# A change to a kernel

A Trainium2 kernel in raw Bass. Each change is traced through the code before it is run; then its result is given, and at the end why.

## The inputs

From the reference program:

~~~python
D_MODEL = 2048
BATCH = 1
SEQ = 256
DEPTH = 1
CHUNK = 64
D_BRANCH = D_MODEL // 2
HEAD_DIM = 64
RWKV_HEADS = D_BRANCH // HEAD_DIM
ATTN_HEADS = D_BRANCH // HEAD_DIM
LORA_DECAY = 64
LORA_ICLR = 64
DECAY_SCALE = 0.606531
PAST_CHUNKS = 8
PAST = PAST_CHUNKS * CHUNK
BAND = (PAST_CHUNKS + 1) * CHUNK
REL_CLIP = 256
N_BRANCH = 2
NORM_EPS = 1e-6
GN_EPS = 64e-5
IN_SIZES = (D_BRANCH,) * 8 + (D_MODEL,) * 2
D_IN = sum(IN_SIZES)
_first_inputs = first_inputs
_narrow_inputs = first_inputs
N_HEADS = 16
HEAD_DIM_2 = 128
N_KV_HEADS = 4
KV_REP = N_HEADS // N_KV_HEADS
D_ATTN = N_HEADS * HEAD_DIM_2
D_KV = N_KV_HEADS * HEAD_DIM_2
IDX_HEADS = 8
IDX_DIM = 64
TOPK_MAX = 256
Q_BLOCK = 128
SGU_CHUNK = 128
SGU_GROUPS = 16
D_SGU = D_MODEL
SGU_GROUP_DIM = D_SGU // SGU_GROUPS
D_FF = 4 * D_MODEL
REL_BUCKETS = 32
REL_MAX_DIST = 128
EPS = 1e-6
N_BRANCHES = 2
_first_inputs_2 = second_inputs
_narrow_inputs_2 = second_inputs
MIX_WIDTH = D_MODEL
POOL_WIDTH = MIX_WIDTH // 2
def setup_inputs(seed=0):
    out = dict(first_inputs(seed))
    for name, value in second_inputs(seed + 1).items():
        if name != "x":
            out[name + "_2"] = value
    for name, value in third_inputs(seed + 2).items():
        if name != "x":
            out[name + "_3"] = value
    return out
def setup_inputs(seed=0):
    import zlib
    import numpy as np
    out = dict(_drawn_inputs(seed))
    spreads = {}
    factors = {'rel_bias_2': 8.0,
     'norm1_g_2': 8.0,
     'sgu_ln_g_2': 8.0,
     'sgu_ln_b_2': 8.0,
     'sgu_b_2': 8.0,
     'norm2_g_2': 5.285}
    for name, (base, spread) in spreads.items():
        noise = np.random.default_rng([zlib.crc32(name.encode()), seed]).standard_normal(out[name].shape)
        drawn = base * np.exp(spread * noise) if base else spread * noise
        out[name] = __import__('jax').numpy.asarray(drawn.astype(out[name].dtype))
    for name, factor in factors.items():
        out[name] = (out[name] * factor).astype(out[name].dtype)
    return out
~~~

## The kernel

This version passes the check below. Parts that the changes do not touch are left out, as marked.

~~~python
from contextlib import ExitStack
import math
import numpy as np
import concourse.bass as bass
from concourse import mybir
F32 = mybir.dt.float32
I32 = mybir.dt.int32
F32R = mybir.dt.float32r
ALU = mybir.AluOpType
ACT = mybir.ActivationFunctionType
AX = mybir.AxisListType.X
P = 128
TOK = 256
D = 2048
DB = 1024
DC = D // P
BC = DB // P
# ... lines 18 to 60 left out
    def did(self, v, ins):
        self.n += 1
        ins.then_inc(self.stepped, 1)
        v.wait_ge(self.stepped, self.n)
# ... lines 65 to 77 left out
    def did(self, ins, step):
        assert self.steps[self.at % len(self.steps)] == step, (step, self.steps[self.at % len(self.steps)])
        self.at += 1
        ins.then_inc(self.s, 1)
    def value(self, step, i=0):
        return i * len(self.steps) + self.steps.index(step) + 1
    def wait(self, eng, step, i=0):
        eng.wait_ge(self.s, self.value(step, i))
def build_kernel(nc, I, out_dram):
    ctx = ExitStack()
    with ctx:
# ... lines 89 to 98 left out
        with nc.sbuf_tensor("high", [P, HIGHN], F32) as high:
# ... lines 100 to 107 left out
        ident = sb("ident", [P, P])
# ... lines 109 to 112 left out
        sp_ = ctx.enter_context(nc.psum_tensor("sidep", [P, 4, 512], F32))
# ... lines 114 to 142 left out
        S, order = {}, []
# ... lines 144 to 225 left out
        eye2 = consts[:, 768:832]
# ... lines 227 to 234 left out
        filled, made, turned, copied, masks_made = (sem(x) for x in ("filled", "made", "turned", "copied", "masks_made"))
# ... lines 236 to 257 left out
        def start_pool(pool):
            yield 0
            pool.memset(prow, 0.0).then_inc(filled, 1)
            pool.memset(ident[:, :], 0.0).then_inc(filled, 1)
# ... lines 262 to 264 left out
            pool.affine_select(out=ident[:, :], in_=ident[:, :], compare_op=ALU.not_equal, fill=1.0,
# ... lines 266 to 290 left out
            for q in range(2):
                half = slice(64 * q, 64 * q + 64)
                keep(mask_su[half, 0:64], -1, [[1, 64]], -1)
                keep(mask_su[half, 64:128], 0, [[1, 64]], -1)
                keep(eye2[half, :], 0, [[1, 64]], -1, ALU.is_equal)
# ... lines 296 to 306 left out
        def start_tensor(pe):
# ... lines 308 to 310 left out
            pe.transpose(sp_[:, 3, 0:16], prow[0:16, 0, :], ident[0:16, 0:16]).then_inc(turned, 1)
            for g in range(8):
# ... lines 313 to 316 left out
                for c in range(2):
                    for t in range(2):
                        m = pe.transpose(sp_[:, g % 3, c * TOK + t * P:c * TOK + t * P + P],
                                         xrow[:, t, (2 * g + c) * P:(2 * g + c + 1) * P], ident[:, :])
                m.then_inc(turned, 1)
# ... lines 322 to 326 left out
            for t in range(3):
                m = pe.transpose(sp_[:, 3, t * P:(t + 1) * P], prow[:, t, :], ident[:, :])
            m.then_inc(turned, 1)
        def spread(pe, bank, columns, after):
            pe.wait_ge(n_rooted, after)
            for t in range(columns):
                m = pe.matmul(sp_[:, bank, t * P:(t + 1) * P], root[:, t:t + 1].to_broadcast([P, P]), ident[:, :],
                              start=True, stop=True, skip_group_check=True)
            return m
        def start_scalar(act):
            yield 0
            for g in range(8):
                act.wait_ge(copied, g + 2)
                for c in range(2 * g, 2 * g + 2):
                    m = act.activation(x_parts[:, c, 0, :], xt[:, c, :], ACT.Copy, scale=par("pre", c))
# ... lines 342 to 351 left out
        def start_vector(v):
            yield 0
            v.wait_ge(turned, 1)
            v.tensor_copy(prm[:, 0:16], sp_[:, 3, 0:16]).then_inc(copied, 1)
            for g in range(9):
                if g < 8:
                    v.wait_ge(turned, g + 2)
# ... lines 359 to 374 left out
            v.wait_ge(turned, 10)
# ... lines 376 to 392 left out
        class Rms:
# ... lines 394 to 411 left out
            def square(self, act, b, src, gain=None):
# ... lines 413 to 415 left out
                m = act.activation(to[0].rearrange("p (c t) -> p c t", t=TOK), src, ACT.Square)
                if self.sets == 2:
                    for c in range(self.chunks):
                        m = act.activation(to[1][:, c * TOK:(c + 1) * TOK], src[:, c, :], ACT.Square, scale=gain(c))
# ... lines 420 to 498 left out
        class Split:
            def __init__(self, src, c0, ready, free, scale=1.0, to=x_parts):
                self.src, self.c0, self.ready, self.free, self.scale, self.to = src, c0, ready, free, scale, to
                self.n = src.shape[1]
                self.xs0 = counts["xs"]
                counts["xs"] += self.n // 4
            def scalar(self, act):
                for g in range(self.n // 4):
# ... lines 507 to 510 left out
                    act.activation(self.to[:, self.c0 + 4 * g:self.c0 + 4 * g + 4, 0, :], self.src[:, 4 * g:4 * g + 4, :],
                                   ACT.Copy, scale=self.scale).then_inc(x_high_split, 1)
            def vector(self, v):
                for g in range(self.n // 4):
# ... lines 515 to 517 left out
                    v.scalar_tensor_tensor(self.to[:, c:c + 4, 1, :], self.src[:, 4 * g:4 * g + 4, :], self.scale,
# ... lines 519 to 526 left out
        hidden, before = high[:, 14336:14592], high[:, 14592:14849]
# ... lines 528 to 565 left out
        def lora_tensor(pe):
# ... lines 567 to 569 left out
            for c in range(DC):
                yield 17 + c
                pe.matmul(sp_[:, 2, 0:TOK], lw[:, c, :], xt[:, c, :], start=(c == 0), stop=(c == DC - 1), skip_group_check=True)
                mm = pe.matmul(sp_[:, 3, 0:TOK], lm[:, c, :], xt[:, c, :], start=(c == 0), stop=(c == DC - 1), skip_group_check=True)
            mm.then_inc(lora_hidden, 1)
            yield 37
            pe.wait_ge(lora_shifted, 3)
            for g in range(4):
# ... lines 578 to 580 left out
                for k in range(2):
                    mm = pe.matmul(sp_[:, 3, k * TOK:(k + 1) * TOK],
                                   a2s[64:128, (2 * g + k) * P:(2 * g + k + 1) * P], hidden[64:128, :],
                                   start=True, stop=True, skip_group_check=True)
                mm.then_inc(lora_projected, 1)
# ... lines 586 to 597 left out
        r_, k_, v_ = (area(high, 8192 + 2048 * n, BC) for n in range(3))
        class Attention1:
            DV = ["q_staged", "scored0", "max0", "max0b", "scored1", "max1", "max1b",
                  "rec0", "prob0", "rec1", "prob1", "gated"]
            AC = ["k_staged", "v_staged", "v_turned", "e0", "e0b", "e1", "e1b", "pt0", "pt1"]
            PE = ["v_tok", "s0", "s1", "turned0", "o0", "turned1", "o1"]
            def __init__(self, th, mem, base, v_tok):
# ... lines 605 to 613 left out
                self.dv, self.ac, self.pe_ = (Steps(sem(f"att1_{n}_{th}"), s) for n, s in (("vector", self.DV), ("scalar", self.AC), ("tensor", self.PE)))
# ... lines 615 to 656 left out
            def scalar(self, act):
                dv, ac, pe_, sc, small = self.dv, self.ac, self.pe_, self.sc, self.small
                for i in range(4):
# ... lines 660 to 662 left out
                    ac.did(act.activation(self.k_st[:, ::-1], k1[:, j, :], ACT.Copy), "k_staged")
                    ac.did(act.activation(self.v_st[:, ::-1], v1[:, j, :], ACT.Copy), "v_staged")
                    yield t0 + 2
                    pe_.wait(act, "v_tok", i)
                    ac.did(act.activation(self.v_tok, self.y[:, 0:256].rearrange("p (t c) -> p t c", t=2), ACT.Copy), "v_turned")
# ... lines 668 to 674 left out
                    for hh in range(2):
                        yield t0 + 7 + 2 * hh
                        pe_.wait(act, f"turned{hh}", i)
                        if hh:
                            pe_.wait(act, "o0", i)
                        ac.did(act.activation(self.p_t, self.y[:, 0:384], ACT.Copy), f"pt{hh}")
            def tensor(self, pe):
                dv, ac, pe_, sc = self.dv, self.ac, self.pe_, self.sc
                x, y, p_t, v_tok = self.x, self.y, self.p_t, self.v_tok
                for i in range(4):
                    j, t0 = 2 * i + self.th, 12 * i
                    yield t0 + 1
                    ac.wait(pe, "v_staged", i)
                    for t in range(2):
                        m = pe.transpose(y[:, t * P:(t + 1) * P], self.v_st[:, t * P:(t + 1) * P], ident[:, :])
                    pe_.did(m, "v_tok")
                    for hh in range(2):
                        hs = slice(64 * hh, 64 * hh + 64)
                        if hh:
                            yield t0 + 3
                            dv.wait(pe, "scored0", i)
                        pe.matmul(x[:, 0:128], q1[hs, j, 0:128], self.k_st[hs, 128:256], start=True, stop=True, skip_group_check=True)
                        pe_.did(pe.matmul(x[:, 128:384], q1[hs, j, 128:256], self.k_st[hs, :], start=True, stop=True, skip_group_check=True), f"s{hh}")
                    for hh in range(2):
                        hs = slice(64 * hh, 64 * hh + 64)
                        yield t0 + 6 + 2 * hh
                        dv.wait(pe, f"prob{hh}", i)
                        if hh:
                            ac.wait(pe, "pt0", i)
                        else:
                            ac.wait(pe, "v_turned", i)
                        for n in range(3):
                            m = pe.transpose(y[:, n * P:(n + 1) * P], sc[:, hh, n * P:(n + 1) * P], ident[:, :])
                        pe_.did(m, f"turned{hh}")
                        yield t0 + 8 + 2 * hh
                        ac.wait(pe, f"pt{hh}", i)
                        if hh == 0:
                            dv.wait(pe, "scored1", i)
                        pe.matmul(x[hs, 0:128], v_tok[:, 1, hs], p_t[:, 0:128], start=True, stop=True, skip_group_check=True)
                        pe.matmul(x[hs, 128:256], v_tok[:, 0, hs], p_t[:, 128:256], start=True, stop=False, skip_group_check=True)
                        pe_.did(pe.matmul(x[hs, 128:256], v_tok[:, 1, hs], p_t[:, 256:384], start=False, stop=True, skip_group_check=True), f"o{hh}")
            def thread(self, start, pace):
                threads.append(Thread(f"att1_{self.th}", start, pace, sync=self.sync, gpsimd=self.gpsimd, vector=self.vector,
                                      scalar=self.scalar, tensor=self.tensor))
        rwkv_eight = smalls[:, 40:48], smalls[:, 56:64], smalls[:, 64:72], smalls[:, 72:80]
# ... lines 720 to 727 stand in the diff
            PO = ["a_scaled", "kmod", "r_scaled", "rk"] + [f"al{l}" for l in range(1, 6)] + ["bonus_v"]
            AC = ["decay", "p_in", "p_ex", "p_inv", "p_chunk", "tok_vb", "tok_k", "bonus"]
            AC += [f"y{l}" for l in range(1, 6)] + [f"w{c}" for c in range(4)] + ["y_out", "y_squared"]
            PE = ["decay_logits", "cumulated", "ab", "ak", "tok_vb", "tok_k", "bonus", "n0"]
            for l in range(1, 6):
                PE += [f"y{l}", f"xx{l}"]
            for c in range(4):
                PE += [f"w{c}", f"sa{c}"] + ([f"st{c}"] if c < 3 else [])
            PE += ["o", "mean", "var", "var_spread"]
            TICKS = 66
            FIRST = 8
            def __init__(self, th, take, more):
                self.th = th
                self.kn, self.sqr = more(256), more(256)
                b = take
                c4 = lambda x: x.rearrange("p (c t) -> p c t", c=4)
                early = b(768)
                self.sg = early[:, 0:256].rearrange("p (t c) -> p t c", t=2)
                self.p_in, self.p_ex = early[:, 256:512], early[:, 512:768]
                self.tok = early.rearrange("p (g c n) -> p g c n", g=3, c=4)
                mid = b(1024)
                self.p_inv, self.kmod, self.tmp = (mid[:, 256 * n:256 * n + 256] for n in (0, 2, 3))
                self.al = mid[:, 0:512].rearrange("p (u c s) -> p u c s", u=2, c=4)
                self.xx = mid[:, 512:1024].rearrange("p (u c s) -> p u c s", u=2, c=4)
                yb = b(256)
                self.yb = c4(yb)
                self.w0b, self.stp, self.states = yb[:, 0:64], yb[:, 64:128], (yb[:, 128:192], yb[:, 192:256])
                self.bonus = b(256)
                rk = b(256)
                self.rk, self.sa = rk, c4(rk)
                self.zrb = b(512).rearrange("p (c g t) -> p c g t", c=4, g=2)
                self.b_t, self.k_t = b(256), b(256)
                self.y, self.ysq = self.b_t, self.k_t
                self.ab, self.ak = c4(b(512)), c4(b(512))
                self.pc = smalls[:, 32 + 4 * th:36 + 4 * th]
                self.nrm = smalls[:, 40 + 4 * th:44 + 4 * th]
                self.inv = smalls[:, 56 + 4 * th:60 + 4 * th]
                self.x, self.yk = sp_[:, 2 * th, :], sp_[:, 2 * th + 1, :]
                self.pair = sp_[:, 2 * th:2 * th + 2, :].rearrange("p b t -> p (b t)")[:, 256:768].rearrange("p (u c s) -> p u c s", u=2, c=4)
                self.dv, self.ac, self.pe_, self.po = (Steps(sem(f"rwkv_{n}_{th}"), s) for n, s in (
                    ("vector", self.DV), ("scalar", self.AC), ("tensor", self.PE), ("pool", self.PO)))
                self.dk = Steps(sem(f"rwkv_norm_vector_{th}"), ["kk", "kk_squared", "norm_copied", "kk_normed"])
                self.pk = Steps(sem(f"rwkv_norm_tensor_{th}"), ["kk_norm", "norm_spread"])
            def gpsimd(self, pool):
                dv, ac, pe_, po = self.dv, self.ac, self.pe_, self.po
                for i in range(4):
                    j, t0 = 2 * i + self.th, self.FIRST + self.TICKS * i
# ... lines 775 to 787 left out
                    for l in range(1, 6):
                        yield t0 + 10 + 4 * (l - 1)
                        if l == 1:
                            dv.wait(pool, "ab", i)
                        else:
                            pe_.wait(pool, "n0" if l == 2 else f"y{l - 2}", i)
                        po.did(pool.tensor_tensor(self.al[:, l % 2], self.ab[:, :, 0:64],
                                                  level[:, l, :].rearrange("p (o t) -> p o t", o=1).to_broadcast([P, 4, 64]), ALU.mult), f"al{l}")
                    yield t0 + 40
                    ac.wait(pool, "bonus", i)
                    po.did(pool.tensor_tensor(self.bonus, self.bonus, v_[:, j, :], ALU.mult), "bonus_v")
            def vector(self, v):
# ... lines 800 to 803 left out
                eye4, m4 = over4(eye2, 64), over4(mask_su, 128)
                def squares(i):
                    k = k_[:, 2 * i + self.th, :]
                    if i:
                        dv.wait(v, "b_hat", i - 1)
# ... lines 809 to 818 left out
                        norm_roots.wait(v, "rooted", i)
                        norm_roots.did(v.tensor_scalar(rwkv_eight[1], rwkv_eight[1], 1e12, None, ALU.min), "inverted")
                def normed(i):
                    self.pk.wait(v, "norm_spread", i)
                    self.dk.did(v.tensor_tensor(self.kn, x[:, 256:512], self.kn, ALU.mult), "kk_normed")
                    self.dk.wait(v, "kk_normed", i)
                for i in range(4):
                    j, t0 = 2 * i + self.th, self.FIRST + self.TICKS * i
                    pr = lambda name: par(name, j)
                    if i == 0:
                        yield 0
                        v.wait_ge(mixed, 36)
                        v.wait_ge(masks_made, MASKS)
                        v.wait_ge(lora_activated, 9)
                        squares(0)
                        yield 2
                        roots(0)
                        yield 6
                        normed(0)
                    yield t0 + 2
                    ac.wait(v, "decay", i)
                    sg = self.sg.rearrange("p t c -> p (t c)")
                    dv.did(v.tensor_scalar(sg, sg, 0.5, 0.5, ALU.mult, ALU.add), "sigmoid")
                    yield t0 + 4
                    if i:
                        dv.wait(v, "xx5", i - 1)
                    dv.did(v.tensor_tensor(self.tmp, self.kn, aT[:, j, :], ALU.mult), "kka")
                    yield t0 + 6
                    ac.wait(v, "p_inv", i)
                    dv.did(v.tensor_tensor(self.zrb[:, :, 1, :], c4(r_[:, j, :]), c4(self.p_in), ALU.mult), "r_hat")
                    dv.did(v.scalar_tensor_tensor(self.zrb[:, :, 0, :], c4(self.kn), -1.0, c4(self.p_ex), ALU.mult, ALU.mult), "z_hat")
                    dv.wait(v, "kka", i)
                    dv.did(v.tensor_tensor(self.b_t, self.tmp, self.p_inv, ALU.mult), "b_hat")
                    po.wait(v, "kmod", i)
                    dv.did(v.tensor_tensor(self.k_t, self.kmod, self.p_inv, ALU.mult), "k_hat")
                    yield t0 + 9
                    pe_.wait(v, "ab", i)
                    dv.did(v.tensor_tensor(self.ab, c4(y), m4, ALU.mult), "ab")
                    dv.wait(v, "ab", i)
# ... lines 858 to 863 stand in the diff
                    for l in range(1, 6):
                        t = t0 + 14 + 4 * (l - 1)
                        yield t + 3
                        pe_.wait(v, f"xx{l}", i)
                        dv.wait(v, f"xx{l - 1}" if l > 1 else "x0", i)
                        if l < 5:
                            dv.did(v.tensor_tensor(self.xx, self.pair, self.xx, ALU.add), f"xx{l}")
                        else:
                            dv.did(v.tensor_tensor(self.xx[:, 0], c4(x[:, 256:512]), self.xx[:, 0], ALU.add), "xx5")
                    for c in range(4):
                        t = t0 + 34 + 6 * c
                        yield t + 3
                        pe_.wait(v, f"sa{c}", i)
                        dv.did(v.tensor_copy(self.sa[:, c, :], y[:, 0:64]), f"sa{c}")
                        if c == 0 and i < 3:
                            yield t + 4
                            squares(i + 1)
                        if c == 1 and i < 3:
                            roots(i + 1)
                        yield t + 5
                        if c == 0:
                            pe_.wait(v, "st0", i)
                            dv.did(v.tensor_scalar(self.states[0], x[:, 64:128], self.pc[:, 0:1], None, ALU.mult), "st0")
                        elif c < 3:
                            pe_.wait(v, f"st{c}", i)
                            dv.did(v.tensor_tensor(self.stp, x[:, 64:128], self.states[(c - 1) % 2], ALU.add), f"st_sum{c}")
                            dv.wait(v, f"st_sum{c}", i)
                            dv.did(v.tensor_scalar(self.states[c % 2], self.stp, self.pc[:, c:c + 1], None, ALU.mult), f"st{c}")
                        if c == 2 and i < 3:
                            normed(i + 1)
                    yield t0 + 59
                    pe_.wait(v, "mean", i)
                    dv.did(v.scalar_tensor_tensor(self.y, x[:, 0:256], -1.0 / 64, self.y, ALU.mult, ALU.add), "y_centred")
                    yield t0 + 62
                    pe_.wait(v, "var", i)
                    dv.did(v.tensor_scalar(self.nrm, x[:, 256:260], 1.0 / 64, 64e-5, ALU.mult, ALU.add), "variance")
                    if self.th == 1:
                        for rw in rwkv:
                            rw.dv.wait(v, "variance", i)
                        deviation_roots.did(rwkv_root.run(v, *rwkv_eight), "inverted")
                    yield t0 + 66
                    pe_.wait(v, "var_spread", i)
                    dv.did(v.tensor_tensor(self.y, y[:, 0:256], self.y, ALU.mult), "y_normed")
                    dv.wait(v, "y_normed", i)
                    dv.did(v.tensor_scalar(self.y, self.y, pr("ln_g"), pr("ln_b"), ALU.mult, ALU.add), "y_scaled")
                    po.wait(v, "bonus_v", i)
                    dv.wait(v, "y_scaled", i)
                    dv.did(v.tensor_tensor(v_[:, j, :], self.y, self.bonus, ALU.add), "y_bonus")
                    dv.wait(v, "y_bonus", i)
            def scalar(self, act):
                dv, ac, pe_ = self.dv, self.ac, self.pe_
                x, y = self.x, self.yk
                th = lambda a: a.rearrange("p (h t) -> p h t", h=2)
                for i in range(4):
                    t0 = self.FIRST + self.TICKS * i
                    yield t0 + 1
                    pe_.wait(act, "decay_logits", i)
                    ac.did(act.activation(self.sg, x[:, 0:256].rearrange("p (t c) -> p t c", t=2), ACT.Tanh, scale=0.5), "decay")
                    yield t0 + 4
                    pe_.wait(act, "cumulated", i)
                    cum = x.rearrange("p (h g t) -> p h g t", h=2, g=2)
                    ac.did(act.activation(th(self.p_in), cum[:, :, 0, :], ACT.Exp, bias=centre[:, 0:1], scale=-DECAY), "p_in")
                    ac.did(act.activation(th(self.p_ex), cum[:, :, 1, :], ACT.Exp, bias=centre[:, 0:1], scale=-DECAY), "p_ex")
                    ac.did(act.activation(th(self.p_inv), cum[:, :, 0, :], ACT.Exp, bias=centre[:, 1:2], scale=DECAY), "p_inv")
                    ac.did(act.activation(self.pc.rearrange("p (h c) -> p h c", h=2), cum[:, :, 0, 63:128:64], ACT.Exp, scale=-DECAY), "p_chunk")
# ... lines 929 to 937 stand in the diff
                        pe_.wait(act, f"y{l}", i)
                        ac.did(act.activation(self.yb, x[:, 0:256].rearrange("p (c s) -> p c s", c=4), ACT.Copy), f"y{l}")
                    for c in range(4):
                        yield t0 + 35 + 6 * c
                        pe_.wait(act, f"w{c}", i)
                        ac.did(act.activation(self.w0b, x[:, 0:64], ACT.Copy), f"w{c}")
                    yield t0 + 57
                    pe_.wait(act, "o", i)
                    ac.did(act.activation(self.y, y[:, 256:512], ACT.Copy), "y_out")
                    yield t0 + 60
                    dv.wait(act, "y_centred", i)
                    ac.did(act.activation(self.ysq, self.y, ACT.Square), "y_squared")
            def tensor(self, pe):
                dv, ac, pe_, po = self.dv, self.ac, self.pe_, self.po
                x, y = self.x, self.yk
                HS = [slice(0, 64), slice(64, 128)]
                ACROSS = [(HS[0], HS[1]), (HS[1], HS[0])]
                def mm(out, lhs, rhs, start=True, stop=True):
                    return pe.matmul(out, lhs, rhs, start=start, stop=stop, skip_group_check=True)
                def spread(to):
                    for t in range(2):
                        for h, s in enumerate(HS):
                            m = mm(to[s, t * P:(t + 1) * P], self.inv[:, 2 * t + h:2 * t + h + 1].to_broadcast([P, 64]), ident[:, :])
                    return m
                def norms(i):
                    self.dk.wait(pe, "kk_squared", i)
                    for t in range(2):
                        m = mm(x[:, 128 + 2 * t:130 + 2 * t], self.sqr[:, t * P:(t + 1) * P], headpair)
                    self.pk.did(m, "kk_norm")
                def norm_spread(i):
                    norm_roots.wait(pe, "inverted", i)
                    self.pk.did(spread(x[:, 256:512]), "norm_spread")
                for i in range(4):
                    j, t0 = 2 * i + self.th, self.FIRST + self.TICKS * i
                    if i == 0:
                        yield 1
                        norms(0)
                        yield 4
                        norm_spread(0)
                    yield t0
                    if i:
                        dv.wait(pe, "variance", i - 1)
                    else:
                        self.dk.wait(pe, "kk_normed", 0)
                    for t in range(2):
                        m = mm(x[:, t * P:(t + 1) * P], t1[0:65, t * P:(t + 1) * P], w2p[0:65, j * P:(j + 1) * P])
                    pe_.did(m, "decay_logits")
                    yield t0 + 3
                    dv.wait(pe, "sigmoid", i)
                    for t in range(2):
                        m = mm(x[:, t * 256:(t + 1) * 256], self.sg[:, t, :], tri)
                    pe_.did(m, "cumulated")
                    yield t0 + 8
                    dv.wait(pe, "b_hat", i)
                    for c in range(4):
                        for s in HS:
                            m = mm(y[s, c * 128:(c + 1) * 128], self.b_t[s, c * 64:(c + 1) * 64], self.zrb[s, c].rearrange("p g t -> p (g t)"))
                    pe_.did(m, "ab")
                    dv.wait(pe, "k_hat", i)
                    ac.wait(pe, "p_chunk", i)
                    for c in range(4):
                        for s in HS:
                            m = mm(x[s, c * 128:(c + 1) * 128], self.k_t[s, c * 64:(c + 1) * 64], self.zrb[s, c].rearrange("p g t -> p (g t)"))
# ... lines 1001 to 1022 stand in the diff
                            mm(y[s, c * 64:(c + 1) * 64], self.al[s, 0, c, :], eye2[s, :])
                        for s, o in ACROSS:
                            m = mm(x[o, 256 + c * 64:256 + (c + 1) * 64], eye2[s, :], self.al[s, 0, c, :])
                    pe_.did(m, "n0")
                    for l in range(1, 6):
                        t = t0 + 14 + 4 * (l - 1)
                        yield t
                        if l == 1:
                            ac.wait(pe, "bonus", i)
                        po.wait(pe, f"al{l}", i)
                        dv.wait(pe, "x0" if l == 1 else f"xx{l - 1}", i)
                        for c in range(4):
                            for s, o in ACROSS:
                                m = mm(x[o, c * 64:(c + 1) * 64], self.al[s, l % 2, c, :], self.xx[s, 1, c, :])
                        pe_.did(m, f"y{l}")
                        yield t + 2
                        ac.wait(pe, f"y{l}", i)
                        for c in range(4):
                            if l < 5:
                                for s, o in ACROSS:
                                    mm(y[s, c * 64:(c + 1) * 64], self.xx[o, 0, c, :], self.yb[o, c, :])
                            for s, o in ACROSS:
                                m = mm(x[o, 256 + c * 64:256 + (c + 1) * 64], self.yb[o, c, :], self.xx[o, 0, c, :])
                        pe_.did(m, f"xx{l}")
                    for c in range(4):
                        t = t0 + 34 + 6 * c
                        yield t
                        dv.wait(pe, f"st{c - 1}" if c else "xx5", i)
                        if c == 3 and i < 3:
                            self.dk.wait(pe, "kk_normed", i + 1)
                        for s, o in ACROSS:
                            if c:
                                mm(x[o, 0:64], self.zrb[s, c, 0, :], self.states[(c - 1) % 2][s, :], True, False)
                            m = mm(x[o, 0:64], self.ak[s, c, 0:64], self.tok[s, 0, c, :], c == 0, True)
                        pe_.did(m, f"w{c}")
                        yield t + 2
                        ac.wait(pe, f"w{c}", i)
                        for s, o in ACROSS:
                            m = mm(y[s, 0:64], self.xx[o, 0, c, :], self.w0b[o, :])
                        pe_.did(m, f"sa{c}")
                        if c == 1 and i < 3:
                            norms(i + 1)
                        if c == 2 and i < 3:
                            norm_spread(i + 1)
                        yield t + 4
                        dv.wait(pe, f"sa{c}", i)
                        if c == 1 and i < 3:
                            self.dk.wait(pe, "norm_copied", i + 1)
                        if c < 3:
                            for s in HS:
                                mm(x[s, 64:128], self.tok[s, 1, c, :], self.sa[s, c, :], True, False)
                                m = mm(x[s, 64:128], self.tok[s, 2, c, :], self.tok[s, 0, c, :], False, True)
                            pe_.did(m, f"st{c}")
                        for s in HS:
                            oc = y[s, 256 + c * 64:256 + (c + 1) * 64]
                            if c:
                                mm(oc, self.states[(c - 1) % 2][s, :], self.zrb[s, c, 1, :], True, False)
                            mm(oc, self.sa[s, c, :], self.ab[s, c, 64:128], c == 0, False)
                            m = mm(oc, self.tok[s, 0, c, :], self.ak[s, c, 64:128], False, True)
                        if c == 3:
                            pe_.did(m, "o")
                    yield t0 + 58
                    ac.wait(pe, "y_out", i)
                    pe_.did(mm(x[:, 0:256], headones[:, :], self.y), "mean")
                    yield t0 + 61
                    ac.wait(pe, "y_squared", i)
                    for t in range(2):
                        m = mm(x[:, 256 + 2 * t:258 + 2 * t], self.ysq[:, t * P:(t + 1) * P], headpair)
                    pe_.did(m, "var")
                    yield t0 + 65
# ... lines 1093 to 1097 left out
        class Attention:
            def __init__(self, name, th, base, q, k_of, v_of, groups, rep, scale, nlog, places):
                self.name, self.th, self.rep, self.scale, self.nlog = name, th, rep, scale, nlog
                self.q, self.k_of, self.v_of = q, k_of, v_of
                self.groups = list(range(th, groups, 2))
# ... lines 1103 to 1108 left out
                DV, AC, PE = ["v_staged", "k_staged"], ["v_tok"], ["v_tok"]
                for r in range(rep):
                    DV += [f"q{r}"] + [f"log{r}_{n}" for n in range(nlog)] + [f"max{r}", f"maxb{r}", f"w{r}", f"rec{r}", f"p{r}", f"out{r}"]
                    AC += [f"e{r}", f"pt{r}"]
                    PE += [f"s{r}", f"t{r}", f"o{r}"]
                self.dv, self.ac, self.pe_ = (Steps(sem(f"{name}_{n}_{th}"), s) for n, s in (("vector", DV), ("scalar", AC), ("tensor", PE)))
                self.places = places
                self.ticks = 2 + places[-1] * rep
            def vector(self, v):
                dv, ac, pe_, sc, small, q = self.dv, self.ac, self.pe_, self.sc, self.small, self.q
                for i, g in enumerate(self.groups):
# ... lines 1120 to 1150 left out
            def scalar(self, act):
                dv, ac, pe_, sc, small = self.dv, self.ac, self.pe_, self.sc, self.small
                for i, g in enumerate(self.groups):
# ... lines 1154 to 1156 left out
                    ac.did(act.activation(self.v_tok, self.y[:, 0:256].rearrange("p (t c) -> p t c", t=2), ACT.Copy), "v_tok")
                    for r in range(self.rep):
# ... lines 1159 to 1165 left out
                        ac.did(act.activation(self.p_t, self.y[:, 0:384], ACT.Copy), f"pt{r}")
            def tensor(self, pe):
                dv, ac, pe_, sc, p_t, v_tok = self.dv, self.ac, self.pe_, self.sc, self.p_t, self.v_tok
                x, y = self.x, self.y
                for i, g in enumerate(self.groups):
# ... lines 1171 to 1173 left out
                    for t in range(2):
                        m = pe.transpose(y[:, t * P:(t + 1) * P], self.v_st[:, t * P:(t + 1) * P], ident[:, :])
                    pe_.did(m, "v_tok")
                    for r in range(self.rep):
# ... lines 1178 to 1186 left out
                        for n in range(3):
                            m = pe.transpose(y[:, n * P:(n + 1) * P], sc[:, n * P:(n + 1) * P], ident[:, :])
# ... lines 1189 to 1219 left out
        def bias2_vector(v):
# ... lines 1221 to 1223 left out
            for b, (first, last) in enumerate(bucket_edges()):
# ... lines 1225 to 1240 left out
        def select_tensor(pe):
            yield 0
            wait_scaled(pe, "index2", 2)
            for t in range(2):
                m = pe.transpose(sp_[:, 0, t * 8:(t + 1) * 8], wi[:, t * P:(t + 1) * P], ident[64:72, 64:72])
# ... lines 1246 to 1249 left out
            for n in range(8):
                yield 2 + n
                s = slice(64 * (n % 2), 64 * (n % 2) + 64)
# ... lines 1253 to 1258 left out
        def select_vector(v):
# ... lines 1260 to 1290 left out
            for t, (c0, w) in enumerate(((0, 128), (128, 256))):
# ... lines 1292 to 1304 left out
        class Attention2(Attention):
# ... lines 1306 to 1321 left out
            def sync(self, sp):
                for i, g in enumerate(self.groups):
# ... lines 1324 to 1357 left out
        def sgu_tensor(pe):
# ... lines 1359 to 1372 left out
            for t in range(2):
                m = pe.matmul(sp_[:, 2, t * P:(t + 1) * P], root[:, t:t + 1].to_broadcast([P, P]), ident[:, :],
# ... lines 1375 to 1431 left out
        class Gating:
            DV = ["normed", "shifted", "w_turned", "biased", "out"]
            AC = ["tok"]
            PE = ["turned", "mixed"]
            def __init__(self, th):
# ... lines 1437 to 1439 left out
                self.tok = low[:, base + 256:base + 640].rearrange("p (n s) -> p n s", n=3)
                self.x, self.y = sp_[:, 2 * th, :], sp_[:, 2 * th + 1, :]
                self.dv, self.ac, self.pe_ = (Steps(sem(f"sgu_{n}_{th}"), s) for n, s in (("vector", self.DV), ("scalar", self.AC), ("tensor", self.PE)))
            def vector(self, v):
                dv, ac, pe_ = self.dv, self.ac, self.pe_
                for i in range(8):
# ... lines 1446 to 1455 left out
                    ac.wait(v, "tok", i)
                    dv.did(v.tensor_tensor(self.tok[:, 2, :], self.x[:, 256:384], tri128, ALU.mult), "w_turned")
# ... lines 1458 to 1466 left out
            def scalar(self, act):
                for i in range(8):
                    yield 7 * i + 3
                    self.pe_.wait(act, "turned", i)
                    self.ac.did(act.activation(self.tok[:, 0:2, :], self.x[:, 0:256].rearrange("p (n s) -> p n s", n=2), ACT.Copy), "tok")
            def tensor(self, pe):
                dv, ac, pe_ = self.dv, self.ac, self.pe_
                for i in range(8):
# ... lines 1475 to 1482 left out
                    for t in range(2):
                        pe.transpose(self.x[:, t * P:(t + 1) * P], self.vn[:, t * P:(t + 1) * P], ident[:, :])
                    pe_.did(pe.transpose(self.x[:, 256:384], ws[:, g, :], ident[:, :]), "turned")
# ... lines 1486 to 1489 left out
                    for t in range(2):
                        m = pe.matmul(self.y[:, t * P:(t + 1) * P], self.tok[:, t, :], self.tok[:, 2, :],
# ... lines 1492 to 1513 left out
            def did(ins):
                nonlocal n
                n += 1
                ins.then_inc(tables, 1)
                v.wait_ge(tables, n)
# ... lines 1519 to 1542 left out
        def pool_pool(pool):
# ... lines 1544 to 1546 left out
            for g, win in enumerate(WINDOWS):
# ... lines 1548 to 1557 left out
        def pool_vector(v):
            n = 0
            def did(ins):
                nonlocal n
                n += 1
                ins.then_inc(window_sums, 1)
                v.wait_ge(window_sums, n)
# ... lines 1565 to 1568 left out
            for g, win in enumerate(WINDOWS):
                src = u3[:, 2 * g:2 * g + 2, :]
                w0, k = src, 1
# ... lines 1572 to 1579 left out
                v.tensor_tensor(d3[:, 2 * g:2 * g + 2, :], w0, src, ALU.subtract).then_inc(diffed, 1)
# ... lines 1581 to 1600 left out
        def pool_scalar(act):
            for g in range(4):
                yield (5, 9, 14, 19)[g]
                act.wait_ge(pool_mixed, g + 1)
                for j in range(2):
                    act.activation(yp[:, 2 * g + j, :], sp_[:, g, j * TOK:(j + 1) * TOK], ACT.Copy,
# ... lines 1607 to 1610 left out
            for c in range(8):
                m = act.activation(yp_parts[:, c, 0, :], yp[:, c, :], ACT.Copy, scale=par("pout", c))
# ... lines 1613 to 1635 left out
        def ya_scalar(act):
            for h in range(8):
# ... lines 1638 to 1641 left out
                act.activation(ya_parts(h)[:, 0, :], in3[:, 8 + h, :], ACT.Copy, scale=par("aout", h)).then_inc(heads_high, 1)
# ... lines 1643 to 1656 left out
        def turn_tensor(pe):
            for b in range(8):
# ... lines 1659 to 1664 left out
                for t in range(2):
                    for c in range(2):
                        m = pe.transpose(sp_[:, 1 + b % 3, (2 * t + c) * P:(2 * t + c + 1) * P],
                                         xt[:, 2 * b + c, t * P:(t + 1) * P], ident[:, :])
                m.then_inc(out_turned, 1)
        def turn_scalar(act):
            for b in range(8):
                yield 8 * b + 1
                act.wait_ge(out_turned, b + 1)
                act.activation(rowsb[:, :, 256 * b:256 * b + 256], sp_[:, 1 + b % 3, :].rearrange("p (t c) -> p t c", t=2),
                               ACT.Copy).then_inc(out_copied, 1)
            act.wait_ge(n_rooted, final3.rooted)
            for n in range(4):
                act.wait_ge(out_copied, 2 * n + 2)
                act.activation(rowsb[:, 0, 512 * n:512 * n + 512], rowsb[:, 0, 512 * n:512 * n + 512], ACT.Copy,
# ... lines 1680 to 1734 left out
        def sums_scalar(act, s, b, phase):
            k = s.block0 + b
            if phase == 0:
# ... lines 1738 to 1740 left out
                act.activation(lo_half[:, k % 2], gp[:, k % 2, :, 1, :], ACT.Copy).then_inc(lo_copied, 1)
# ... lines 1742 to 1744 left out
            if phase == (3 if s.name in on_pool else 1):
# ... lines 1746 to 1754 left out
                elif s.name.startswith("up"):
                    act.wait_ge(finished_up, up_count(s.name, b))
                    act.activation(ff_parts[:, 2 * b:2 * b + 2, 0, :], st, ACT.Copy).then_inc(ff_high_split, 1)
            if phase == 2:
                c = slice(2 * b, 2 * b + 2)
                if s.name == "out":
# ... lines 1761 to 1763 left out
                    for n in (2 * b, 2 * b + 1):
                        m = act.activation(o1[:, n, :], o1[:, n, :], ACT.Copy, scale=par("post", n))
                    m.then_inc(o_gained, 1)
                elif s.name == "down3_1":
# ... lines 1768 to 1770 left out
                    for n in (2 * b, 2 * b + 1):
                        m = act.activation(xt[:, n, :], xt[:, n, :], ACT.Copy, scale=par("final3", n))
                    m.then_inc(gained, 1)
            if s.name in next_norm and phase == split_phase(s):
                c = slice(2 * b, 2 * b + 2)
                norm, gain, _ = next_norm[s.name]
                act.wait_ge(finished, fin_count(s.name, b))
                for n in (2 * b, 2 * b + 1):
                    m = act.activation(x_parts[:, n, 0, :], xt[:, n, :], ACT.Copy, scale=gains(gain, n))
# ... lines 1780 to 1799 left out
        def sums_vector(v, s, b, phase):
# ... lines 1801 to 1829 left out
            if phase == 1:
# ... lines 1831 to 1838 left out
                elif s.name == "branch":
                    kind, col = branch_block(b)
                    c = slice(2 * col, 2 * col + 2)
# ... lines 1842 to 1854 left out
                elif s.name in residuals:
                    c = slice(2 * b, 2 * b + 2)
# ... lines 1857 to 1862 left out
            elif phase == (3 if s.name in on_pool else 2):
                if s.name == "zr":
# ... lines 1865 to 1868 left out
                    v.tensor_tensor(v_[:, 2 * b:2 * b + 2, :], v_[:, 2 * b:2 * b + 2, :], st, ALU.mult).then_inc(finished, 1)
# ... lines 1870 to 1922 left out
        y_split = Split(v_, 8, y_ready, (S["zr"].end, S["zr"].end)).thread("y_r", at("branch") + 0.34)
        def gates_sync(sp):
# ... lines 1925 to 1929 left out
            for b in range(16):
# ... lines 1931 to 1933 left out
                c = slice(2 * col + 16 * (1 - kind), 2 * col + 16 * (1 - kind) + 2)
# ... lines 1935 to 1986 left out
        def post_scalar(act):
            for g in range(4):
# ... lines 1989 to 1991 left out
                for c in range(4 * g, 4 * g + 4):
                    if g == 0 and c % 2 == 0:
                        act.wait_ge(first_stored, c // 2 + 1)
                    m = act.activation(x_parts[:, c, 0, :], xt[:, c, :], ACT.Copy, scale=par("norm1", c))
# ... lines 1996 to 2064 left out
        def load_unit(sp, u):
# ... lines 2066 to 2068 left out
            for src, c0, width in s.source(b, n // 2):
                sp.dma_start(ring[:, u % RING, :, c0:c0 + width], src).then_inc(unit_loaded[u % RING], 16)
        def split_high(act, q):
# ... lines 2072 to 2078 left out
            act.activation(w_parts[:, q % PARTS, 0], ring[:, u % RING, SLOT * (q % 2):SLOT * (q % 2) + SLOT, :], ACT.Copy).then_inc(high_split, 1)
# ... lines 2080 to 2215 left out
~~~

## The check

Each version is built for the chip and then run in the instruction-level simulator with its race detector on. The run must end, and the outputs must be finite and agree with the reference within bounds. A version can fail by a data race, a semaphore race, a deadlock, NaN or inf, wrong values, a read of memory that it has not written, or a refusal by the build. The simulator fills memory that was never written with NaN and refuses most reads of bytes that still belong to an earlier tile.

## Change 1, to the kernel above

~~~diff
--- before.py
+++ after.py
@@ -720,8 +720,11 @@
         rwkv_root = InverseRoot(sem("rwkv_root"))
         norm_roots = Steps(sem("rwkv_norm_roots"), ["rooted", "inverted"])
         deviation_roots = Steps(sem("rwkv_deviation_roots"), ["inverted"])
+        HALVES = [slice(0, 64), slice(64, 128)]
+        def by_pairs(bank, groups):
+            return bank.rearrange("p (g c h n) -> p g c h n", g=groups, c=2, h=2)
         class Rwkv:
-            DV = ["sigmoid", "kka", "r_hat", "z_hat", "b_hat", "k_hat", "ab", "al0", "ak", "x0"] + [f"xx{l}" for l in range(1, 6)]
+            DV = ["sigmoid", "kka", "r_hat", "z_hat", "b_hat", "k_hat", "ab", "al0", "ak", "tok_vb_odd", "tok_k_odd", "x0"] + [f"xx{l}" for l in range(1, 6)]
             for c in range(4):
                 DV += [f"sa{c}"] + ([f"st_sum{c}", f"st{c}"] if 0 < c < 3 else [f"st{c}"] if c == 0 else [])
             DV += ["y_centred", "variance", "y_normed", "y_scaled", "y_bonus"]
@@ -858,6 +861,15 @@
                     dv.did(v.tensor_tensor(self.al[:, 0], self.ab[:, :, 0:64], over4(level[:, 0, :], 64), ALU.mult), "al0")
                     pe_.wait(v, "ak", i)
                     dv.did(v.tensor_tensor(self.ak, c4(x), m4, ALU.mult), "ak")
+                    yield t0 + 11
+                    pe_.wait(v, "tok_vb", i)
+                    for h in range(2):
+                        m = v.tensor_copy(self.tok[HALVES[h], 0:2, 1::2, :], by_pairs(y, 2)[HALVES[1], :, :, h, :])
+                    dv.did(m, "tok_vb_odd")
+                    pe_.wait(v, "bonus", i)
+                    for h in range(2):
+                        m = v.tensor_copy(self.tok[HALVES[h], 2, 1::2, :], by_pairs(x[:, 0:256], 1)[HALVES[1], 0, :, h, :])
+                    dv.did(m, "tok_k_odd")
                     yield t0 + 13
                     pe_.wait(v, "n0", i)
                     dv.did(v.tensor_tensor(self.xx, self.pair, eye2.rearrange("p (o q t) -> p o q t", o=1, q=1).to_broadcast([P, 2, 4, 64]), ALU.add), "x0")
@@ -929,9 +941,14 @@
                     yield t0 + 11
                     pe_.wait(act, "tok_vb", i)
                     dv.wait(act, "k_hat", i)
-                    ac.did(act.activation(self.tok[:, 0:2], y.rearrange("p (g c n) -> p g c n", g=2, c=4), ACT.Copy), "tok_vb")
+                    for h in range(2):
+                        m = act.activation(self.tok[HALVES[h], 0:2, 0::2, :], by_pairs(y, 2)[HALVES[0], :, :, h, :], ACT.Copy)
+                    ac.did(m, "tok_vb")
                     pe_.wait(act, "bonus", i)
-                    ac.did(act.activation(self.tok[:, 2], x[:, 0:256].rearrange("p (c n) -> p c n", c=4), ACT.Copy), "tok_k")
+                    for h in range(2):
+                        m = act.activation(self.tok[HALVES[h], 2, 0::2, :], by_pairs(x[:, 0:256], 1)[HALVES[0], 0, :, h, :], ACT.Copy)
+                    ac.did(m, "tok_k")
+                    dv.wait(act, "tok_k_odd", i)
                     ac.did(act.activation(self.bonus, x[:, 256:512], ACT.Copy), "bonus")
                     for l in range(1, 6):
                         yield t0 + 15 + 4 * (l - 1)
@@ -1001,22 +1018,20 @@
                     pe_.did(m, "ak")
                     yield t0 + 10
                     dv.wait(pe, "ab", i)
-                    for g in range(2):
-                        for c in range(4):
-                            for s in HS:
-                                src = v_[s, j, c * 64:(c + 1) * 64] if g == 0 else self.b_t[s, c * 64:(c + 1) * 64]
-                                m = mm(y[s, g * 256 + c * 64:g * 256 + (c + 1) * 64], src, eye2[s, :])
+                    for g, src in enumerate((v_[:, j, :], self.b_t)):
+                        for p in range(2):
+                            m = pe.transpose(y[:, g * 256 + p * P:g * 256 + (p + 1) * P], src[:, p * P:(p + 1) * P], ident[:, :])
                     pe_.did(m, "tok_vb")
                     dv.wait(pe, "ak", i)
-                    for c in range(4):
-                        for s in HS:
-                            m = mm(x[s, c * 64:(c + 1) * 64], self.k_t[s, c * 64:(c + 1) * 64], eye2[s, :])
+                    for p in range(2):
+                        m = pe.transpose(x[:, p * P:(p + 1) * P], self.k_t[:, p * P:(p + 1) * P], ident[:, :])
                     pe_.did(m, "tok_k")
                     po.wait(pe, "rk", i)
                     pe_.did(mm(x[:, 256:512], headones[:, :], self.rk), "bonus")
                     yield t0 + 12
                     dv.wait(pe, "al0", i)
                     ac.wait(pe, "tok_vb", i)
+                    dv.wait(pe, "tok_vb_odd", i)
                     ac.wait(pe, "bonus", i)
                     for c in range(4):
                         for s, o in ACROSS:
~~~

### Trace

1. The diff, in order.
 - New names `HALVES` and `by_pairs(bank, groups)` in the scope of `build_kernel`.
 - `Rwkv.DV` gains "tok_vb_odd" and "tok_k_odd" between "ak" and "x0".
 - Vector gains a block at `t0 + 11`: two copies out of `y` (bank 2th+1), two out of `x[:, 0:256]` (bank 2th), into odd chunks of `self.tok`.
 - Scalar: "tok_vb" and "tok_k" become two activations each, into even chunks; a wait on "tok_k_odd" precedes "bonus".
 - Tensor: 16 + 8 small matmuls against `eye2` become 4 + 2 transposes against `ident`; n0 gains a wait on "tok_vb_odd".

2. Layout before the change. `mm(y[s, g*256+c*64...], src[s, c*64...], eye2[s, :])` computes lhsT.T @ rhs, so y[64h+m, g*256+64c+n] = src[64h+n, 64c+m]. The full copy gave tok[64h+m, g, c, n] that value. The readers `self.tok[s, 0, c, :]`, `[s, 1, c, :]`, `[s, 2, c, :]` still expect it.

3. Layout after. The transpose gives y[r, g*256+128p+q] = src[q, 128p+r]. With r = 64e+m and q = 64h+n, chunk 2p+e lies on half e, at column g*256+128p+64h+n. `by_pairs(y, 2)` splits 512 as g=2, c=2, h=2, n=64, whose c is this p.
 - g=0, p=0, e=0, h=1: source partitions 0-63, columns 64-127; target tok[64:128, 0, 0, :]. Matches step 2.
 - g=0, p=1, e=1, h=0: source partitions 64-127, columns 128-191; target tok[0:64, 0, 3, :], since `1::2` has elements 1 and 3. Matches.
 - g=1, p=1, e=1, h=1: columns 448-511, target tok[64:128, 1, 3, :]. Matches.
 For x, `by_pairs(x[:, 0:256], 1)` splits 256 as 1, 2, 2, 64, and p=1, h=0 reads columns 128-191 into chunks 2 (Scalar) and 3 (Vector). Shapes are [64,2,2,64] on both sides for y, [64,2,64] for x. All eight combinations of chunk and head are covered for each g.

4. Operand legality. Each input and output starts at partition 0 or 64, over 64 partitions, with later dims inside a row. Inputs are fp32 PSUM, outputs SBUF, on Scalar and Vector, which both reach PSUM. Input start and output start differ in half of them. The Trainium skill's VectorE page tracks the input's and the output's start quadrants separately and lists a mismatch hazard only for two SBUF inputs; these copies have one, from PSUM. The transposes use fp32 [128,128] with `ident[:, :]`, the form that `Attention1` uses, and `ident` has its own allocation.

5. Step accounting. `Steps.did` asserts the order. Vector emits ab, al0, ak, tok_vb_odd, tok_k_odd, x0, exactly as the list has them. `value` is computed from the list: tok_k_odd is value 11 at i=0, x0 is 12. `squares`, `roots` and `normed` count on `dk` and `norm_roots`, so they do not shift it. The visible waits go by name. Each did sits on the second instruction of a pair; these engines' queues are strict FIFO by the skill's page, and the pair's outputs reach only readers waiting for that second one.

6. Do Scalar and Vector collide in one PSUM bank? After pe "tok_vb", Scalar reads y on partitions 0-63 and Vector reads y on 64-127, possibly at once. The Trainium skill's PSUM page says a collision is per bank and 32-partition quadrant, with different quadrants of one bank measured clean. Quadrants 0,1 and 2,3 are disjoint. The same split holds for x after pe "bonus". The following `act.activation(self.bonus, x[:, 256:512], ...)` covers all four quadrants, and `dv.wait(act, "tok_k_odd", i)` holds it behind Vector's x reads. That closes.

7. Does Tensor write a bank under these reads? While y is read, the PE writes only x (tok_k, bonus). Both x readers wait for "bonus", the PE's last write there. The next PE writes are n0: y[s, c*64...] and x[o, 256...]. For y, the waits on ac "tok_vb" and dv "tok_vb_odd" cover both readers. For x, ac "bonus" is issued by Scalar after it passed "tok_k_odd", so Vector's read is finished transitively. Before tok_vb the PE waits for dv "ab", the last y reader; before tok_k for dv "ak", the last x reader, with "p_chunk" awaited earlier for Scalar.

8. Who else uses the bytes of tok? `early` holds sg (g=0), p_in (g=1), p_ex (g=2).
 - sg: read by the PE in "cumulated"; Vector's write follows pe "tok_vb", later in PE order.
 - p_in, p_ex: written by Scalar before "p_inv", which Vector awaited; read by Vector in r_hat and z_hat. The chain b_hat, pe "ab", dv "ab", pe "tok_vb" orders those reads before Vector's write.
 - Scalar's writes keep `dv.wait(act, "k_hat", i)`.
 - Even and odd chunks are separate 64-column runs, so the two engines' concurrent writes share no byte.
 The Pool lines that produce kmod and rk are left out; on what is printed they name no region of `early`.

9. Does the PE read an odd chunk too early? The first tok reader is the w0 matmul at t0+34; it waits for dv "xx5", past tok_k_odd in the same counter. tok[s, 1, c, :] and tok[s, 2, c, :] come later still. Even chunks are complete by ac "bonus", awaited at n0. For i=1 the new Vector write follows pe "tok_vb" of i=1, behind all of iteration 0's PE reads.

10. Can the new waits form a cycle? Vector at t0+11 waits only for pe "tok_vb" and "bonus", issued at t0+10. These need dv "ab", dv "ak" (both at t0+9, ahead of the new block) and po "rk". Pool's rk precedes al1 in its order. Scalar at t0+11 waits for Vector, and Vector's block waits for no Scalar step. The PE at t0+12 waits for both. Vector already reached "bonus" indirectly through n0 at t0+13. Middle and last trips, i=2 and i=3, have the same pattern.

11. Accumulation bits. Nothing is mid-accumulation in either bank at t0+10, since the ab, ak and bonus matmuls are each start and stop. Later groups in these banks start afresh: n0, w, sa and st all begin with start=True. `p` and `h` as loop names shadow nothing printed in those methods.

12. Weighing. No fault has been found. The riskiest access is Vector's read of `y`/`x` alongside Scalar's in the same bank; it is closed by the disjoint halves and, for the full-width read, by `dv.wait(act, "tok_k_odd", i)`. The remainder of doubt lies in the omitted Pool lines and in how finely bank use is judged. The forecast is a pass.

Verdict before the run: it passes the check (chance of passing: 88 in 100).

### Result

The version passed the check. It also gave the right result on a Trainium2 chip.

## Why change 1 passed

A near version failed with a data race:

~~~text
PsumBankConflict: PSUM bank conflict (core 0): Activation READ(sidep) and the earlier PE WRITE(sidep) both use PSUM bank 5, partitions 0-31, and nothing orders them: the earlier instruction is PE instruction #2261 and engine Activation is only synchronized with PE instructions through #2248.
Prior Instruction I-4605 :  PE Matmult out=[dt.float32@sidep_set+704:[[2048, 64], [1, 64]]] in=[dt.float32@high_set+1052608:[[16384, 64], [1, 64]], dt.float32@high_set+1052096:[[16384, 64], [1, 64]]] start_tensor_calc=True stop_tensor_calc=True tile_size=(64, 64) tile_position=(64, 0) 
[cut]
~~~

From that version to this one (the hunks that bear on the fault; 2 others are left out):

~~~diff
--- before.py
+++ after.py
@@ -859,4 +862,13 @@
                     pe_.wait(v, "ak", i)
                     dv.did(v.tensor_tensor(self.ak, c4(x), m4, ALU.mult), "ak")
+                    yield t0 + 11
+                    pe_.wait(v, "tok_vb", i)
+                    for h in range(2):
+                        m = v.tensor_copy(self.tok[HALVES[h], 0:2, 1::2, :], by_pairs(y, 2)[HALVES[1], :, :, h, :])
+                    dv.did(m, "tok_vb_odd")
+                    pe_.wait(v, "bonus", i)
+                    for h in range(2):
+                        m = v.tensor_copy(self.tok[HALVES[h], 2, 1::2, :], by_pairs(x[:, 0:256], 1)[HALVES[1], 0, :, h, :])
+                    dv.did(m, "tok_k_odd")
                     yield t0 + 13
                     pe_.wait(v, "n0", i)
@@ -928,5 +940,14 @@
                     ac.did(act.activation(self.pc.rearrange("p (h c) -> p h c", h=2), cum[:, :, 0, 63:128:64], ACT.Exp, scale=-DECAY), "p_chunk")
                     yield t0 + 11
+                    pe_.wait(act, "tok_vb", i)
+                    dv.wait(act, "k_hat", i)
+                    for h in range(2):
+                        m = act.activation(self.tok[HALVES[h], 0:2, 0::2, :], by_pairs(y, 2)[HALVES[0], :, :, h, :], ACT.Copy)
+                    ac.did(m, "tok_vb")
                     pe_.wait(act, "bonus", i)
+                    for h in range(2):
+                        m = act.activation(self.tok[HALVES[h], 2, 0::2, :], by_pairs(x[:, 0:256], 1)[HALVES[0], 0, :, h, :], ACT.Copy)
+                    ac.did(m, "tok_k")
+                    dv.wait(act, "tok_k_odd", i)
                     ac.did(act.activation(self.bonus, x[:, 256:512], ACT.Copy), "bonus")
                     for l in range(1, 6):
@@ -934,14 +955,4 @@
                         pe_.wait(act, f"y{l}", i)
                         ac.did(act.activation(self.yb, x[:, 0:256].rearrange("p (c s) -> p c s", c=4), ACT.Copy), f"y{l}")
-                        if l <= 3:
-                            yield t0 + 16 + 4 * (l - 1)
-                            pe_.wait(act, f"tok{l - 1}", i)
-                            dv.wait(act, "k_hat", i)
-                            for odd in range(2):
-                                from_ = slice(64 * odd, 64 * odd + 64)
-                                turned = y[from_, 256:512].rearrange("p (c h n) -> p c h n", c=2, h=2)
-                                for h in range(2):
-                                    m = act.activation(self.tok[64 * h:64 * h + 64, l - 1, odd::2, :], turned[:, :, h, :], ACT.Copy)
-                            ac.did(m, f"tok{l - 1}")
                     for c in range(4):
                         yield t0 + 35 + 6 * c
@@ -1008,9 +1019,18 @@
                     yield t0 + 10
                     dv.wait(pe, "ab", i)
+                    for g, src in enumerate((v_[:, j, :], self.b_t)):
+                        for p in range(2):
+                            m = pe.transpose(y[:, g * 256 + p * P:g * 256 + (p + 1) * P], src[:, p * P:(p + 1) * P], ident[:, :])
+                    pe_.did(m, "tok_vb")
                     dv.wait(pe, "ak", i)
+                    for p in range(2):
+                        m = pe.transpose(x[:, p * P:(p + 1) * P], self.k_t[:, p * P:(p + 1) * P], ident[:, :])
+                    pe_.did(m, "tok_k")
                     po.wait(pe, "rk", i)
                     pe_.did(mm(x[:, 256:512], headones[:, :], self.rk), "bonus")
                     yield t0 + 12
                     dv.wait(pe, "al0", i)
+                    ac.wait(pe, "tok_vb", i)
+                    dv.wait(pe, "tok_vb_odd", i)
                     ac.wait(pe, "bonus", i)
                     for c in range(4):
@@ -1031,11 +1051,4 @@
                                 m = mm(x[o, c * 64:(c + 1) * 64], self.al[s, l % 2, c, :], self.xx[s, 1, c, :])
                         pe_.did(m, f"y{l}")
-                        if l <= 3:
-                            if l > 1:
-                                ac.wait(pe, f"tok{l - 2}", i)
-                            src = (v_[:, j, :], self.b_t, self.k_t)[l - 1]
-                            for p in range(2):
-                                m = pe.transpose(y[:, 256 + p * P:256 + (p + 1) * P], src[:, p * P:(p + 1) * P], ident[:, :])
-                            pe_.did(m, f"tok{l - 1}")
                         yield t + 2
                         ac.wait(pe, f"y{l}", i)
~~~

The easiest break is PE writing bank `y` while the token copies still read it. Here all transposes into `y` precede "tok_vb", and PE then writes only `x` until n0. Before n0 stand `ac.wait(pe, "tok_vb", i)`, `dv.wait(pe, "tok_vb_odd", i)` and `ac.wait(pe, "bonus", i)`. Scalar reaches "bonus" only after `dv.wait(act, "tok_k_odd", i)`, so Vector's reads of `x` are covered too.

The near version put the transposes inside the level loop, into `y[:, 256:512]`. Scalar signalled `y{l}` first and read that half of `y` afterwards. PE's next waits ended with `ac.wait(pe, f"y{l}", i)`, after which it wrote `y[s, c * 64:(c + 1) * 64]`, other columns of the same bank and quadrants.

The message's PE write fits: `sidep_set+704` is bank 1 of `sidep`, column 192, the c = 3 slice for th = 0, and `tile_position=(64, 0)` matches the `ACROSS` pair that writes partitions 0 to 63. The printed part does not name the Scalar instruction, but the numbers fit the tok copy: #2261 is the thirteenth PE instruction after #2248, and the first c = 3 write into `y` is the thirteenth matmul after PE's `ac.wait(pe, f"y{l}", i)`.

The deciding rule is the PSUM page's: two engines must be ordered by bank and quadrant, not by address. It also lets Scalar and Vector read different halves of one bank together, as this version does.

The trace in hindsight. The forecast was right. Step 7 decided it, by following every PE write into `y` and `x` to waits on both readers; step 6 covered the simultaneous reads, and step 3 the index mapping. Step 8 rested partly on left-out Pool lines for `kmod` and `rk`. The result settles the doubt left in step 12 about how finely bank use is judged: the checker accepts Scalar and Vector on disjoint quadrants of one bank, and the chip gave the right result with the same split.

To carry over. When transposes or copies are moved to other steps in a PSUM bank that matmuls also use, check that the next PE write to the same bank and quadrants waits for every reader of it, even where the columns are disjoint. A wait on a step that the reader signals before its read does not cover that read.
